# A change to a kernel

A Trainium2 kernel in raw Bass. Each change is traced through the code before it is run; then its result is given, and at the end why.

## The inputs

From the reference program:

~~~python
D_MODEL = 1024
BATCH = 1
SEQ = 1024
DEPTH = 1
MIX_WIDTH = D_MODEL
RET_WIDTH = MIX_WIDTH // 2
RET_HEADS = 4
RET_HEAD_DIM = RET_WIDTH // RET_HEADS
SB_WIDTH = MIX_WIDTH - RET_WIDTH
SB_HEADS = 8
SB_HEAD_DIM = SB_WIDTH // SB_HEADS
IN_PROJ_WIDTH = 4 * RET_WIDTH + 3 * SB_WIDTH
RET_CHUNK = 128
SB_BLOCK = 128
ROPE_BASE = 10000.0
N_EXPERTS = 32
TOP_K = 4
D_FF = D_MODEL
SWIGLU_LIMIT = 7.0
SWIGLU_ALPHA = 1.702
MOE_BLOCK = 128
EPS = 1e-6
kernel_name = "hymba_retention_stickbreaking_moe"
_drawn_inputs = setup_inputs
def setup_inputs(seed: int = 0) -> dict:
    key = jax.random.key(seed)
    ks = jax.random.split(key, 16)
    f32 = jnp.float32
    nrm = lambda k, shape, scale: jax.random.normal(k, shape, f32) * scale
    return {
        "x": nrm(ks[0], (BATCH, SEQ, D_MODEL), 1.0),
        "attn_norm_g": 1.0 + nrm(ks[1], (DEPTH, D_MODEL), 0.02),
        "w_in": nrm(ks[2], (DEPTH, D_MODEL, IN_PROJ_WIDTH), D_MODEL ** -0.5),
        "ret_norm_g": 1.0 + nrm(ks[3], (DEPTH, RET_HEADS, RET_HEAD_DIM), 0.02),
        "sb_q_norm_g": 1.0 + nrm(ks[4], (DEPTH, SB_HEAD_DIM), 0.02),
        "sb_k_norm_g": 1.0 + nrm(ks[5], (DEPTH, SB_HEAD_DIM), 0.02),
        "w_out": nrm(ks[6], (DEPTH, MIX_WIDTH, D_MODEL), MIX_WIDTH ** -0.5),
        "ffn_norm_g": 1.0 + nrm(ks[7], (DEPTH, D_MODEL), 0.02),
        "w_router": nrm(ks[8], (DEPTH, D_MODEL, N_EXPERTS), D_MODEL ** -0.5),
        "b_router": nrm(ks[9], (DEPTH, N_EXPERTS), 0.01),
        "w_gate_up": nrm(ks[10], (DEPTH, N_EXPERTS, D_MODEL, 2 * D_FF), D_MODEL ** -0.5),
        "b_gate_up": nrm(ks[11], (DEPTH, N_EXPERTS, 2 * D_FF), 0.02),
        "w_down": nrm(ks[12], (DEPTH, N_EXPERTS, D_FF, D_MODEL), D_FF ** -0.5),
        "b_down": nrm(ks[13], (DEPTH, N_EXPERTS, D_MODEL), 0.02),
    }
def setup_inputs(seed=0):
    import zlib
    import numpy as np
    out = dict(_drawn_inputs(seed))
    spreads = {}
    factors = {'sb_q_norm_g': 3.553,
     'sb_k_norm_g': 3.606,
     'b_gate_up': 5.857,
     'b_down': 6.631,
     'ret_norm_g': 3.289,
     'b_router': 3.039}
    for name, (base, spread) in spreads.items():
        noise = np.random.default_rng([zlib.crc32(name.encode()), seed]).standard_normal(out[name].shape)
        drawn = base * np.exp(spread * noise) if base else spread * noise
        out[name] = __import__('jax').numpy.asarray(drawn.astype(out[name].dtype))
    for name, factor in factors.items():
        out[name] = (out[name] * factor).astype(out[name].dtype)
    return out
~~~

## The kernel

This version passes the check below. Parts that the changes do not touch are left out, as marked.

~~~python
from contextlib import ExitStack
import numpy as np
import concourse.bass as bass
from concourse import mybir
F32 = mybir.dt.float32
U32 = mybir.dt.uint32
I32 = mybir.dt.int32
BF16 = mybir.dt.bfloat16
F32R = mybir.dt.float32r
ALU = mybir.AluOpType
ACT = mybir.ActivationFunctionType
X = mybir.AxisListType.X
P = 128
S = 1024
D = 1024
NT = S // P
KD = D // P
RH = 4
SH = 8
HD = 64
NIN = 3584
CH = 512
SL = 256
HT = NT // 2
NE = 32
OV = 32
GR = P // OV
RO = 2
CAP = 168
SLOTS = P + RO * OV
NH = 1 + RO
TOPK = 4
NB1 = -(-S // CAP) - 1
NX = TOPK * S // CAP + 1
# ... lines 35 to 40 stand in the diff
C_ID, C_ON, C_MB, C_BO, C_LS, C_CA = (P * i for i in range(6))
C_IO = 6 * P
C_I32 = C_IO + NH * P
C_TID = C_I32 + NE
C_TIL = C_TID + NT
C_GV = C_TIL + NT
C_GO = C_GV + NT * RH
C_TH = C_GO + NT * RH
C_IX = C_TH + NB1
C_SEL = C_IX + NX
C_J = C_SEL + NE + 1
C_KEEP = C_J + 1
C_N = C_KEEP + NH
# ... lines 54 to 84 left out
def layer(nc, x, attn_norm_g, w_in, ret_norm_g, sb_q_norm_g, sb_k_norm_g, w_out, ffn_norm_g,
          w_router, b_router, w_gate_up, b_gate_up, w_down, b_down, consts, rope, out):
    with ExitStack() as ctx:
# ... lines 88 to 91 left out
        def sem(name):
            return ctx.enter_context(nc.semaphore(name))
# ... lines 94 to 98 left out
        mix = sb("mix", [P, 8192])
        work = sb("work", [P, 9728])
        cst = sb("cst", [P, C_N])
        small = sb("small", [P, 1154])
        bank = [ctx.enter_context(nc.psum_tensor(f"bank{i}", [P, 512], F32)) for i in range(8)]
        xn_dram = nc.dram_tensor("xn_scratch", [S, D], F32, kind="Internal").ap()
        ident = cst[:, C_ID:C_ID + P]
        no_key = cst[:, C_MB:C_MB + P]
        block_ones = cst[:, C_BO:C_BO + P]
        before = cst[:, C_LS:C_LS + P]
        ones = cst[:, C_ON:C_ON + P]
        causal = cst[:, C_CA:C_CA + P]
        slot_at = cst[:, C_IO:C_IO + NH * P]
        expert_rows = cst[0:3 * NE, C_SEL:C_SEL + NE + 1]
        quarter = cst[:, C_J:C_J + 1]
        in_block = cst[:, C_KEEP:C_KEEP + NH]
        iota_e = cst[:, C_I32:C_I32 + NE]
        tok_id = cst[:, C_TID:C_TID + NT]
        tile_at = cst[:, C_TIL:C_TIL + NT]
        g_v = cst[:, C_GV:C_GV + NT * RH].rearrange("p (i h) -> p i h", h=RH)
        further = cst[:, C_TH:C_TH + NB1]
        iota_x = cst[:, C_IX:C_IX + NX]
        g_o = cst[:, C_GO:C_GO + NT * RH].rearrange("p (i h) -> p i h", h=RH)
        def region(t, at, *shape):
            n = int(np.prod(shape))
            v = t[:, at:at + n]
            if len(shape) == 1:
                return v
            names = "abcd"[:len(shape)]
            return v.rearrange(f"p ({' '.join(names)}) -> p {' '.join(names)}",
                               **{k: s for k, s in zip(names, shape)})
# ... lines 130 to 165 left out
        x2 = region(work, 2048, 2, D)
        xn2 = region(work, 4096, 2, D)
# ... lines 168 to 176 left out
        brt = small[:, 192:224]
        eps = small[:, 888:889]
        logits = region(small, 224, NT, NE)
# ... lines 180 to 183 left out
        f_m = region(small[:, 898:1026].bitcast(BF16), 0, NT, NE)
        before_b = small[:, 1026:1090].bitcast(BF16)
        ones_b = small[:, 1090:1154].bitcast(BF16)
        ssq2, ms2, rstd2 = small[:, 864:872], small[:, 872:880], small[:, 880:888]
# ... lines 188 to 248 left out
        e_x2 = sem("e_x2")
# ... lines 250 to 252 left out
        e_inv = sem("e_inv")
        e_norm = sem("e_norm")
        e_st = [sem(f"e_st{i}") for i in range(2)]
        e_tr = sem("e_tr")
        e_xf = sem("e_xf")
        e_log = sem("e_log")
        e_logb = sem("e_logb")
        b_ok = sem("b_ok")
        f_step = sem("f_step")
        f_exp = sem("f_exp")
        f_rank = sem("f_rank")
        it_step = sem("it_step")
        l_wrap = sem("l_wrap")
        l_pos = sem("l_pos")
# ... lines 267 to 269 left out
        bias_ok = sem("bias_ok")
        gu_in = [sem(f"gu_in{c}") for c in range(4)]
        dn_in = [sem(f"dn_in{c}") for c in range(2)]
        l_hot = sem("l_hot")
        l_id = sem("l_id")
        l_sum = sem("l_sum")
        l_keep = sem("l_keep")
        l_ok = sem("l_ok")
        g_in = sem("g_in")
# ... lines 279 to 283 left out
        m_up = sem("m_up")
        m_sig = sem("m_sig")
        m_gs = sem("m_gs")
# ... lines 287 to 292 stand in the diff
        c_lo = sem("c_lo")
        b_cast = sem("b_cast")
        b_sub = sem("b_sub")
# ... lines 296 to 353 left out
        hid = region(hx, 0, KD, SLOTS)
# ... lines 355 to 365 left out
        pos = region(hx, 6784, NT, NE + 1)
        twx = region(hx[:, 7048:7048 + NT * (NE + 1) * 3 // 2].bitcast(BF16), 0, NT, NE + 1, 3)
        tw_s = region(hx[:, 7444:7444 + NT * 5 // 2].bitcast(BF16), 0, NT, 5)
        pos_s = region(hx, 7464, NT)
        pos_t = region(small, 840, NT)
        it_base = region(hx, 7472, NI)
        it_low = region(hx, 7472 + NI, NI)
        it_f = region(hx, 7472 + 2 * NI, 2, NI)
        it_i = region(hx, 7472 + 4 * NI, 2, NI).bitcast(I32)
        btab = region(small, 224, NE, 16)
        be = region(small, 736, 16)
        l_raw = region(small, 752, NH)
        idx = small[:, 756:756 + NH].bitcast(U32)
        wsel = small[:, 760:760 + NH]
        idx_sc = small[:, 764:764 + NH].bitcast(U32)
        w_sc = small[:, 768:768 + NH]
# ... lines 382 to 401 stand in the diff
        gu_ring = region(ring, 0, KD, 2048)
        dn_ring = region(ring, 16384, KD, D)
        xr = x[0].rearrange("(i p) d -> i p d", p=P)
        outr = out[0].rearrange("(i p) d -> i p d", p=P)
        out_rows = out[0]
        out_quarters = out[0].rearrange("t (j n) -> (t j) n", j=GR)
        xn_quarters = xn_dram.rearrange("t (j n) -> (t j) n", j=GR)
# ... lines 409 to 414 left out
        def _(sp_eng):
# ... lines 416 to 453 left out
            for i in range(NT):
                e.wait_ge(e_x2, 2 * i + 2)
                e.dma_start(outr[i], x2[:, i % 2]).then_inc(e_st[i % 2], 16)
                e.wait_ge(e_norm, i + 1)
# ... lines 458 to 463 stand in the diff
                    e.wait_ge(m_gu, n * 8 + (2 * c - 6))
                    e.dma_start(gu_ring[:, :, c * 512:(c + 1) * 512], gu_r[x_e, c]).then_inc(gu_in[c], 16)
                for c in range(2):
                    e.wait_ge(m_dn, n * 2 + 2)
                    e.dma_start(dn_ring[:, :, c * 512:(c + 1) * 512], dn_r[x_e, c]).then_inc(dn_in[c], 16)
            with e.Fori(1, NE) as n:
                load_expert(n, n)
            e.wait_ge(it_step, IT_STEPS)
            more = e.value_load(it_i[0:1, 1, NI - 1:NI], min_val=0, max_val=NX - 1)
            with e.If(more > 0):
                with e.Fori(NE, more + NE) as n:
                    load_expert(n, e.value_load(it_i[0:1, 0, bass.ds(n, 1)], min_val=0, max_val=NE - 1))
        @block.gpsimd
        def _(e):
            e.dma_start(brt, b_router.to_broadcast([P, NE])).then_inc(rt_in, 16)
            e.dma_start(wr, w_router[0].rearrange("(k p) n -> p k n", p=P)).then_inc(rt_in, 16)
            for th in range(2):
                for q in range(2 * RH):
                    dst = (rqT if q < RH else rkT)[:, q % RH, :]
                    e.wait_ge(prj_free, NG // 2 * th + q + 1)
                    e.tensor_tensor(dst, dst, prj_tmp[:, q % 2], ALU.add).then_inc(rope_ok, 1)
                for c in range(HT * th, HT * (th + 1)):
# ... lines 486 to 488 left out
                    e.tensor_tensor(ob, ob, rs.unsqueeze(2).to_broadcast([P, RH, P]), ALU.mult).then_inc(r_norm, 1)
            e.wait_ge(r_mix, NT)
            e.wait_ge(prj_free, NG)
            e.memset(dv[0:1, 0], 0.0).then_inc(z_zero, 1)
            e.wait_ge(z_zero, 1)
# ... lines 494 to 502 stand in the diff
            e.wait_ge(e_log, NT)
            e.wait_ge(e_st[0], 128)
# ... lines 505 to 515 stand in the diff
                e.sem_inc(pool_go, 1)
                e.indirect_dma_start(out=out_rows, in_=y_m, in_offset=None, compute_op=ALU.add,
                                     out_offset=bass.IndirectOffsetOnAxis(ap=idx_sc[:, 0:1], axis=0)).then_inc(sc_done, 16)
                for r in range(RO):
                    e.indirect_dma_start(out=out_quarters, in_=y_o[:, r], in_offset=None, compute_op=ALU.add,
                                         out_offset=bass.IndirectOffsetOnAxis(ap=idx_sc[:, 1 + r:2 + r], axis=0))\
                        .then_inc(sc_done, 16)
            def block_dmas(n):
# ... lines 524 to 530 stand in the diff
            e.wait_ge(sc_done, 48 * NE + 48)
            e.wait_ge(g_in, 48 * (NE + 1))
            e.wait_ge(it_step, IT_STEPS)
            more = e.value_load(it_i[0:1, 1, NI - 1:NI], min_val=0, max_val=NX - 1)
            with e.If(more > 0):
                with e.Fori(NE, more + NE) as n:
                    block_dmas(n)
                    e.wait_ge(sc_done, n * 48 + 96)
                    e.wait_ge(g_in, n * 48 + 96)
                    e.sem_inc(pool_go, 1)
        @block.scalar
        def _(e):
            e.dma_start(cst[:, :], consts).then_inc(const_in, 16)
# ... lines 544 to 658 left out
            for i in range(NT):
                e.wait_ge(e_x2, 2 * i + 2)
                if i + 2 < NT:
                    e.dma_start(x_re[:, i % 2], xr[i + 2]).then_inc(xr_in[i % 2], 16)
                if i:
                    e.wait_ge(e_sq, i)
                e.activation(e_dump, x2[:, i % 2], ACT.Square, accum_out=ssq2[:, i:i + 1]).then_inc(e_sq, 1)
                e.wait_ge(e_ms, i + 1)
# ... lines 667 to 673 stand in the diff
            e.activation(f_w, f_w, ACT.Exp).then_inc(f_exp, 1)
            e.wait_ge(e_log, NT)
            e.wait_ge(e_st[0], 128)
# ... lines 677 to 682 stand in the diff
                for h in range(g, 3):
                    rows = slice(h * NE, (h + 1) * NE)
                    cp = e.activation(bias_d[rows], b_raw[rows], ACT.Copy)
                cp.then_inc(b_cast, 1)
# ... lines 687 to 700 left out
            def block_act(n):
                for f in range(KD):
# ... lines 703 to 707 left out
                    if 3 <= f < 7:
                        upper(n, f - 2)
                    e.wait_ge(m_hid, n * 8 + (f + 3))
                    e.activation(hid_hi[:, f], hid[:, f, 0:P], ACT.Copy).then_inc(h_hi, 1)
# ... lines 712 to 720 stand in the diff
                    block_act(n)
        @block.tensor
        def _(e):
            def turn_tile(i):
                e.wait_ge(a_norm, i + 1)
                for hf in range(2):
                    m = 2 * i + hf
                    if m >= 4:
                        e.wait_ge(a_hx, m - 3)
                    for q in range(4):
                        mm = e.transpose(bank[4 + m % 4][:, q * P:(q + 1) * P],
                                         x_norm[i % 2][:, (4 * hf + q) * P:(4 * hf + q + 1) * P], ident)
                    mm.then_inc(a_tr, 1)
# ... lines 734 to 736 left out
            e.transpose(bank[3][:, 0:V_N], vec_rows, cst[0:V_N, C_ID:C_ID + V_N]).then_inc(vec_tr, 1)
            def project(g):
# ... lines 739 to 743 left out
                for k in range(KD):
                    if g in (0, NG // 2) and k % 2 == 0:
                        e.wait_ge(xs_lo, 4 * u["th"] + k // 2 + 1)
                    for xs, ws in ((x_hi, w_hi), (x_lo, w_hi), (x_hi, w_lo)):
                        if u["c"] in T_CHUNKS:
                            dst, lhs, rhs = bank[g % 3][:, :], ws[b][:, k, u["s"] * P:(u["s"] + 1) * P], xs[:, k, :]
                        else:
                            dst, lhs, rhs = bank[g % 3][:, 0:SL], xs[:, k, u["s"] * P:(u["s"] + 1) * P], ws[b][:, k, :]
                        mm = e.matmul(dst, lhs, rhs, start=k == 0 and (xs is x_hi and ws is w_hi),
# ... lines 753 to 759 left out
            def retention(th, t):
                c = chunk_at(th, t - 2)
                if c is not None:
                    e.wait_ge(r_norm, c + 1)
                    e.wait_ge(r_k, HT * th + min(t, HT))
                    for h in range(RH):
                        mm = e.transpose(bank[4][:, h * P:(h + 1) * P], o_buf[:, c % 2, h * P:(h + 1) * P], ident)
                    mm.then_inc(r_tr, 1)
                c = chunk_at(th, t - 1)
                if c is not None:
# ... lines 770 to 775 left out
                    for h in range(RH):
                        o = bank[6][:, h * P:(h + 1) * P]
                        mm = e.matmul(o, s_msk[:, c % 2, h * P:(h + 1) * P], rv[:, i, h * P:(h + 1) * P],
                                      start=True, stop=c == 0)
                        if c:
                            mm = e.matmul(o, rqT[:, h, i * P:(i + 1) * P], state[:, h * P:(h + 1) * P],
                                          start=False, stop=True)
                    mm.then_inc(r_out, 1)
                    for h in range(RH):
                        mm = e.matmul(bank[7][:, h * P:(h + 1) * P], k_tok[:, c % 2, h * P:(h + 1) * P],
# ... lines 786 to 837 left out
            def turn_rest(n):
# ... lines 839 to 842 left out
                for t in range(u["n"]):
                    at = u["at"] + t * P
                    mm = e.transpose(bank[4 + n % 2][:, t * P:(t + 1) * P], rem[:, u["row"], at:at + P], ident)
                mm.then_inc(z_tr, 1)
            def values(n):
# ... lines 848 to 853 left out
                for t in range(u["n"]):
                    for m, pr in ((n, slice(0, HD)), (n + 1, slice(HD, P))):
                        h = units[m]["h"]
                        mm = e.matmul(out_bank(u)[pr, cols], dv[:, u["k0"] // P + t, h * HD:(h + 1) * HD],
# ... lines 858 to 875 left out
            def out_proj(i):
                for nh in range(2):
                    g = 2 * i + nh
                    if g >= 4:
                        e.wait_ge(e_x2, g - 3)
                    for k in range(KD):
                        if i == 0:
                            e.wait_ge(es_lo, 10 + k + 1 if nh else (2 if k == 0 else k + 3))
                        elif nh == 0 and k == 0:
                            e.wait_ge(es_lo, 18 + 2 * i)
                        tokens, cols = slice(i * P, (i + 1) * P), slice(nh * CH, (nh + 1) * CH)
                        e.matmul(bank[g % 4][:, :], mix_hi[:, k, tokens], wo_hi[:, k, cols], start=k == 0, stop=False)
                        e.matmul(bank[g % 4][:, :], mix_lo[:, k, tokens], wo_hi[:, k, cols], start=False, stop=False)
                        mm = e.matmul(bank[g % 4][:, :], mix_hi[:, k, tokens], wo_lo[:, k, cols], start=False,
# ... lines 890 to 902 stand in the diff
                if i:
                    e.wait_ge(e_logb, 6 * i - 5)
                for k in range(KD):
                    mm = e.matmul(bank[6][:, 0:NE], xfT[:, i % 2, k, :], wr[:, k, :], start=k == 0, stop=k == KD - 1)
                mm.then_inc(e_log, 1)
# ... lines 908 to 915 left out
            e.wait_ge(e_logb, 6 * NT)
            e.matmul(bank[2][:, 0:NT * NE], before_b, f_m.rearrange("p i e -> p (i e)"), start=True, stop=False,
                     skip_group_check=True)
            for j in range(NT - 1):
                n = NT - 1 - j
                mm = e.matmul(bank[2][:, (j + 1) * NE:NT * NE].rearrange("p (i e) -> p i e", e=NE), ones_b,
                              f_m[:, j:j + 1, :].to_broadcast([P, n, NE]), start=False, stop=j == NT - 2,
                              skip_group_check=True)
            for j in range(NT):
                mm = e.matmul(bank[3][:, 0:NE], ones_b, f_m[:, j, :], start=j == 0, stop=j == NT - 1)
            mm.then_inc(f_rank, 1)
            def token_list():
                for h in range(NH):
                    for i in range(NT):
                        mm = e.matmul(bank[7][:, 5 * h:5 * h + 5], hot[:, i, h * P:(h + 1) * P], tw_s[:, i, :],
                                      start=i == 0, stop=i == NT - 1)
                mm.then_inc(l_sum, 1)
            def turn_tokens():
                for m in range(2):
                    for q in range(4):
                        mm = e.transpose(bank[4 + m][:, q * P:(q + 1) * P], xg[:, (4 * m + q) * P:(4 * m + q + 1) * P], ident)
                    mm.then_inc(g_tr, 1)
                for r in range(RO):
# ... lines 939 to 953 stand in the diff
                return slice(j * OV, (j + 1) * OV)
            def down_bias(t):
                e.matmul(bank[2 + t][:, :], sel, bias_d[:, t * CH:(t + 1) * CH], start=True, stop=False,
                         skip_group_check=True)
            def over_bias():
                for r in range(RO):
                    for j in range(GR):
                        e.matmul(bank[7][quarter_rows(j), r * 2 * P:(r + 1) * 2 * P], sel[:, 0:OV],
                                 bias_d[:, j * 2 * P:(j + 1) * 2 * P], start=r == 0, stop=False, skip_group_check=True)
            def down_main(n, t, k):
# ... lines 964 to 967 left out
                for h, w in ((hid_hi, dn_hi), (hid_lo, dn_hi), (hid_hi, dn_lo)):
                    mm = e.matmul(bank[2 + t][:, :], h[:, k], w[:, t, k], start=False, stop=k == KD - 1 and w is dn_lo,
# ... lines 970 to 978 left out
            def block_matmuls(n, w, tokens):
                e.wait_ge(g_xT, n * 4 + 4)
                for f in range(KD):
# ... lines 982 to 984 left out
                    for part in range(2):
                        for k in range(KD):
                            mm = e.matmul(bank[f % 2][:, part * CAP:part * CAP + w],
# ... lines 988 to 1005 left out
                e.wait_ge(l_ok, n + 2)
# ... lines 1007 to 1013 left out
            def block_pe(n):
                tokens = e.value_load(it_i[0:1, 1, bass.ds(n, 1)], min_val=-S, max_val=S)
                def choose(widths):
# ... lines 1017 to 1019 left out
                    half = len(widths) // 2
                    with e.If(tokens <= widths[half - 1]):
                        choose(widths[:half])
# ... lines 1023 to 1031 stand in the diff
                    block_pe(n)
        @block.vector
        def _(e):
            def normalise(i):
                e.wait_ge(a_sq, i + 1)
                e.tensor_scalar(ms[:, i:i + 1], ssq[:, i:i + 1], 1.0 / D, EPS, ALU.mult, ALU.add).then_inc(a_ms, 1)
# ... lines 1038 to 1042 left out
                e.tensor_scalar(x_norm[i % 2], x_in[i % HT], rstd[:, i:i + 1], None, ALU.mult).then_inc(a_norm, 1)
            def to_raw(i):
                if i >= HT:
                    e.wait_ge(xs_lo, KD // 2)
                for hf in range(2):
                    e.wait_ge(a_tr, 2 * i + hf + 1)
# ... lines 1049 to 1072 left out
            def qk_norm(q):
                u = groups[QK[q]]
                c, th = u["c"], u["th"]
                dst = (sqT if c == 4 else skT)[:, u["row"], th * CH:(th + 1) * CH]
# ... lines 1077 to 1167 left out
            def remaining(n):
# ... lines 1169 to 1180 left out
                e.tensor_tensor_scan(rem[:, u["row"], u["at"]:u["at"] + u["w"]][:, ::-1], stick[:, n % 4, 0:u["w"]][:, ::-1],
                                     least, left, ALU.mult, with_least).then_inc(z_rem, 1)
# ... lines 1183 to 1194 left out
                        pair_low(n // PAIR + 1, (n % PAIR - 9) // 4)
                if n >= 8 and units[n - 8]["ends"] and units[n - 8]["par"] == 1:
                    chain_out(n - 8)
            e.wait_ge(z_pv, NU)
# ... lines 1199 to 1204 stand in the diff
                    g = 2 * i + nh
                    e.wait_ge(e_prj, g + 1)
                    e.tensor_tensor(x2[:, i % 2, nh * CH:(nh + 1) * CH], bank[g % 4][:, :],
                                    x_re[:, i % 2, nh * CH:(nh + 1) * CH], ALU.add).then_inc(e_x2, 1)
                e.wait_ge(e_sq, i + 1)
                e.tensor_scalar(ms2[:, i:i + 1], ssq2[:, i:i + 1], 1.0 / D, EPS, ALU.mult, ALU.add).then_inc(e_ms, 1)
                e.wait_ge(e_root, i + 1)
                e.reciprocal(rstd2[:, i:i + 1], ms2[:, i:i + 1]).then_inc(e_inv, 1)
            def scaled(i):
                for hf in range(2):
                    e.wait_ge(e_tr, 2 * i + hf + 1)
                    if i >= 2:
                        e.wait_ge(e_log, i - 1)
                    g = vecs[:, V_FG + 4 * hf:V_FG + 4 * hf + 4]
                    e.tensor_tensor(xfT[:, i % 2, 4 * hf:4 * hf + 4, :],
                                    bank[4 + hf][:, :].rearrange("p (k t) -> p k t", t=P),
# ... lines 1221 to 1227 stand in the diff
                e.max_index(top_i[:, i, :].bitcast(U32), top_v[:, i, :], logits[:, i, :]).then_inc(e_logb, 1)
                e.wait_ge(e_logb, 6 * i + 3)
                e.tensor_copy(f_i, top_i[:, i, :].bitcast(U32)).then_inc(e_logb, 1)
                e.wait_ge(e_logb, 6 * i + 4)
                e.tensor_tensor(f_a[:, i], f_i[:, 0:4].unsqueeze(2).to_broadcast([P, 4, NE]),
                                iota_e.unsqueeze(1).to_broadcast([P, 4, NE]), ALU.is_equal).then_inc(e_logb, 1)
                e.wait_ge(e_logb, 6 * i + 5)
                e.tensor_reduce(f_m[:, i, :], f_a[:, i].rearrange("p k e -> p e k"), X, ALU.add).then_inc(e_logb, 1)
            e.tensor_copy(before_b, before).then_inc(b_ok, 1)
            e.tensor_copy(ones_b, ones).then_inc(b_ok, 1)
            e.wait_ge(rt_in, 32)
            done = [0]
            def split(upto):
                for raw, upper, lower in list(split_parts())[done[0]:upto]:
                    done[0] += 1
                    e.wait_ge(es_hi, done[0])
                    e.tensor_tensor(lower, raw, upper.bitcast(F32), ALU.subtract).then_inc(es_lo, 1)
# ... lines 1245 to 1252 left out
                    best(i - 2)
            count = [0]
            def step(ins):
                count[0] += 1
# ... lines 1257 to 1270 stand in the diff
            step(e.tensor_copy(twx[:, :, 0:NE, 1], f_t))
# ... lines 1272 to 1285 stand in the diff
                first = it_base[:, bass.ds(n, 1)]
                e.tensor_scalar(pos_t, rank, first, float(S), ALU.is_lt, ALU.mult).then_inc(l_wrap, 1)
                e.wait_ge(l_wrap, n + 1)
                e.scalar_tensor_tensor(pos_s, rank, first, pos_t, ALU.subtract, ALU.add).then_inc(l_pos, 1)
                e.scalar_tensor_tensor(tw_s[:, :, 2:5], pos[:, :, bass.ds(x_e, 1)].to_broadcast([P, NT, 3]),
                                       it_low[:, bass.ds(n, 1)],
                                       twx[:, :, bass.ds(x_e, 1), :].rearrange("p i o c -> p i (o c)"), ALU.is_ge, ALU.mult)
                e.wait_ge(l_pos, n + 1)
                e.tensor_tensor(hot, pos_s.unsqueeze(2).to_broadcast([P, NT, NH * P]),
                                slot_at.unsqueeze(1).to_broadcast([P, NT, NH * P]), ALU.is_equal).then_inc(l_hot, 1)
            def list_out(n):
                sums = bank[7][:, 0:5 * NH].rearrange("p (h c) -> p h c", c=5)
                e.tensor_reduce(l_raw, sums[:, :, 0:2], X, ALU.add).then_inc(l_id, 1)
                e.tensor_reduce(wsel, sums[:, :, 2:5], X, ALU.add)
                e.wait_ge(l_id, n + 1)
                e.tensor_copy(idx[:, 0:1], l_raw[:, 0:1])
                e.tensor_scalar(idx[:, 1:NH], l_raw[:, 1:NH], float(GR), quarter, ALU.mult, ALU.add).then_inc(l_ok, 1)
            def tokens_out(m):
                if m < 2:
                    g = vecs[:, V_FG + 4 * m:V_FG + 4 * m + 4]
                    e.tensor_tensor(xT[:, 4 * m:4 * m + 4, 0:P], bank[4 + m][:, :].rearrange("p (k t) -> p k t", t=P),
                                    g.unsqueeze(2).to_broadcast([P, 4, P]), ALU.mult).then_inc(g_xT, 1)
                else:
                    r = m - 2
                    g = vecs[:, V_FG:V_FG + KD].rearrange("p (j c) -> p c j", c=2)
                    w = min(OV, CAP - P - r * OV)
                    dst = xT[:, :, P + r * OV:P + r * OV + w].rearrange("p (j c) t -> p c j t", c=2)
                    src = bank[6][:, r * 2 * P:(r + 1) * 2 * P].rearrange("p (c j t) -> p c j t", c=2, j=GR)
                    e.tensor_tensor(dst, src[:, :, :, 0:w], g.unsqueeze(3).to_broadcast([P, 2, GR, w]), ALU.mult)\
                        .then_inc(g_xT, 1)
            built = [0]
            def table(ins):
# ... lines 1318 to 1333 stand in the diff
                              bank[m][:, 0:8 * NE].rearrange("p (j e) -> p e j", e=NE)).then_inc(bias_ok, 1)
# ... lines 1335 to 1344 stand in the diff
            for s_ in (m_up, m_gs, m_hid, m_dn):
# ... lines 1346 to 1374 stand in the diff
                e.tensor_tensor(dn_lo[:, nh, k:k + 2], dn_ring[:, k:k + 2, nh * CH:(nh + 1) * CH],
                                dn_hi[:, nh, k:k + 2].bitcast(F32), ALU.subtract).then_inc(c_lo, 1)
# ... lines 1377 to 1383 stand in the diff
                e.wait_ge(m_bias, n + 1)
                for f in range(KD):
                    b = f % 2
                    e.wait_ge(m_gu, n * 8 + (f + 1))
                    e.wait_ge(m_hid, n * 8 + (f + 1))
                    e.tensor_scalar(g1[:, b], bank[b][:, 0:CAP], be[:, f:f + 1], GLIM, ALU.add, ALU.min)\
                        .then_inc(m_gate, 1)
                    e.tensor_scalar(u1[:, b], bank[b][:, CAP:2 * CAP], be[:, 8 + f:9 + f], GLIM + 1.0,
                                    ALU.add, ALU.min).then_inc(m_up, 1)
                    if f:
                        hidden_low(n, f - 1)
                    e.wait_ge(m_sig, n * 8 + (f + 1))
                    e.wait_ge(m_up, n * 8 + (f + 3))
                    e.tensor_tensor(gs[:, b], g1[:, b], sg[:, b], ALU.mult).then_inc(m_gs, 1)
                    e.wait_ge(m_gs, n * 8 + (f + 3))
                    e.scalar_tensor_tensor(hid[:, f, 0:CAP], u1[:, b], 1.0 - GLIM, gs[:, b], ALU.max, ALU.mult)\
# ... lines 1400 to 1406 stand in the diff
                        lower(n, f - 2)
                    if f == 4:
                        e.wait_ge(l_ok, n + 1)
                        e.wait_ge(m_yo, n * 4 + 4)
                        e.wait_ge(sc_done, n * 48 + 48)
                        e.tensor_copy(idx_sc, idx)
                        e.tensor_tensor(w_sc, wsel, in_block, ALU.mult).then_inc(l_keep, 1)
                        e.wait_ge(l_keep, n + 1)
                        e.wait_ge(l_sum, n + 2)
                        list_out(n + 1)
                hidden_low(n, KD - 1)
                for q in range(5, 8):
                    lower(n, q)
# ... lines 1420 to 1427 stand in the diff
                    block_dve(n, e.value_load(it_i[0:1, 0, bass.ds(n, 1)], min_val=0, max_val=NE - 1))
_INS = ["x", "attn_norm_g", "w_in", "ret_norm_g", "sb_q_norm_g", "sb_k_norm_g", "w_out", "ffn_norm_g",
        "w_router", "b_router", "w_gate_up", "b_gate_up", "w_down", "b_down"]
def kernel(**inputs):
# ... lines 1432 to 1437 left out
    args.append(nc.dram_tensor("out_x", (1, S, D), F32, kind="ExternalOutput").ap())
# ... lines 1439 to 1441 left out
~~~

## The check

Each version is built for the chip and then run in the instruction-level simulator with its race detector on. The run must end, and the outputs must be finite and agree with the reference within bounds. A version can fail by a data race, a semaphore race, a deadlock, NaN or inf, wrong values, a read of memory that it has not written, or a refusal by the build. The simulator fills memory that was never written with NaN and refuses most reads of bytes that still belong to an earlier tile.

## Change 1, to the kernel above

~~~diff
--- before.py
+++ after.py
@@ -35,6 +35,7 @@
 NI = NE + NX
 WIDTHS = (140, CAP)
 IT_STEPS = 18
+F_SPREAD = 13
 EPS = 1e-6
 GLIM = 7.0
 GALPHA = 1.702
@@ -287,6 +288,10 @@
         m_hid = sem("m_hid")
         m_dn = sem("m_dn")
         s_sel = sem("s_sel")
+        h_zero = sem("h_zero")
+        p_hot = sem("p_hot")
+        p_list = sem("p_list")
+        p_idx = sem("p_idx")
         h_hi = sem("h_hi")
         h_lo = sem("h_lo")
         c_hi = sem("c_hi")
@@ -382,20 +387,19 @@
         sel = small[:, 776:840].bitcast(BF16)[0:3 * NE]
         bias_d = cst[:, C_MB:C_MB + D // 2].bitcast(BF16)[0:3 * NE]
         hot = region(work[:, 8192:9728].bitcast(BF16), 0, NT, NH * P)
-        f_a = region(work[:, 9216:9728].bitcast(BF16), 0, NT, 4, NE)
+        f_a = region(cst[:, C_MB:C_MB + D // 2].bitcast(BF16), 0, NT, 4, NE)
         f_b = region(work, 0, NT, 4, NE)
         f_t = region(work, 1024, NT, NE)
         f_n = region(work, 1280, NT, NE)
-        f_r = region(work, 1536, NT, NE)
         f_c = region(work, 1792, NT, NE)
-        f_w = region(work, 8960, NT, 4)
-        f_s = region(work, 8992, NT)
-        f_cnt = region(work, 896, NE)
-        f_over = region(work, 928, NE)
-        f_cum = region(work, 960, NE)
-        f_prior = region(work, 992, NX)
-        f_x = region(work, 0, NX, NE)
-        f_y = region(work, 1024, NX, NE)
+        f_w = region(work, 1536, NT, 4)
+        f_s = region(work, 1568, NT)
+        f_cnt = region(mix, 7744, NE)
+        f_over = region(mix, 7776, NE)
+        f_cum = region(mix, 7808, NE)
+        f_prior = region(mix, 7840, NX)
+        f_x = region(mix, 6144, NX, NE)
+        f_y = region(mix, 6944, NX, NE)
         b_rows = region(work, 4096, 2048)[0:NE]
         b_raw = region(work, 6144, D)[0:3 * NE]
         dn_hi, dn_lo = region(work_r, 0, 2, KD, CH), region(mix_r, 0, 2, KD, CH)
@@ -458,6 +462,8 @@
                 e.dma_start(xnr[i], xn2[:, i % 2]).then_inc(e_st[i % 2], 16)
             e.wait_ge(e_prj, 2 * NT)
             for c in range(4):
+                if c == 2:
+                    e.wait_ge(g_in, 48)
                 e.dma_start(gu_ring[:, :, c * 512:(c + 1) * 512], gu_r[0, c]).then_inc(gu_in[c], 16)
             def load_expert(n, x_e):
                 for c in range(4):
@@ -494,9 +500,10 @@
             for i in range(NT):
                 e.wait_ge(z_shift[i // HT], 48)
                 e.tensor_tensor(dv[:, i], sv[:, i], dv[:, i], ALU.subtract).then_inc(z_dv, 1)
-            def gather():
+            def gather_main():
                 e.indirect_dma_start(out=xg, out_offset=None, in_=xn_dram,
                                      in_offset=bass.IndirectOffsetOnAxis(ap=idx[:, 0:1], axis=0)).then_inc(g_in, 16)
+            def gather_over():
                 for r in range(RO):
                     e.indirect_dma_start(out=xg_o[:, r], out_offset=None, in_=xn_quarters,
                                          in_offset=bass.IndirectOffsetOnAxis(ap=idx[:, 1 + r:2 + r], axis=0)).then_inc(g_in, 16)
@@ -505,11 +512,17 @@
             e.wait_ge(e_st[1], 128)
             for g in range(3):
                 e.dma_start(b_raw[g * NE:(g + 1) * NE], b_down[0]).then_inc(sc_done, 16)
-            e.wait_ge(l_ok, 1)
-            e.wait_ge(e_st[0], 128)
-            e.wait_ge(e_st[1], 128)
             e.wait_ge(e_prj, 16)
-            gather()
+            e.memset(hid, 0.0).then_inc(h_zero, 1)
+            e.wait_ge(p_idx, 1)
+            gather_main()
+            e.wait_ge(p_idx, 2)
+            gather_over()
+            e.wait_ge(g_in, 48)
+            for g in range(1, 3):
+                e.wait_ge(b_cast, g)
+                rows = slice(0, 3 * NE) if g == 1 else slice(2 * NE, 3 * NE)
+                e.tensor_tensor(b_raw[rows], b_raw[rows], bias_d[rows], ALU.subtract).then_inc(b_sub, 1)
             def add_rows(n):
                 e.wait_ge(l_keep, n + 1)
                 e.wait_ge(m_yo, n * 4 + 8)
@@ -524,7 +537,8 @@
                 e.wait_ge(l_ok, n + 2)
                 e.wait_ge(sc_done, n * 48 + 48)
                 e.sem_inc(pool_go, 1)
-                gather()
+                gather_main()
+                gather_over()
                 add_rows(n)
             with e.Fori(0, NE) as n:
                 block_dmas(n)
@@ -667,7 +681,6 @@
                 e.activation(ms2[:, i:i + 1], ms2[:, i:i + 1], ACT.Sqrt).then_inc(e_root, 1)
                 e.wait_ge(e_inv, i + 1)
                 if i >= 2:
-                    e.wait_ge(e_tr, 2 * (i - 1))
                     e.wait_ge(e_st[i % 2], 32 * (i // 2))
                 e.activation(xn2[:, i % 2], x2[:, i % 2], ACT.Copy, scale=rstd2[:, i:i + 1]).then_inc(e_norm, 1)
             e.wait_ge(f_step, 1)
@@ -677,6 +690,7 @@
             e.wait_ge(e_st[1], 128)
             e.dma_start(b_rows, b_gate_up[0]).then_inc(bias_in, 16)
             e.wait_ge(sc_done, 48)
+            e.wait_ge(f_step, F_SPREAD)
             e.activation(bias_d, b_raw, ACT.Copy).then_inc(b_cast, 1)
             for g in range(1, 3):
                 e.wait_ge(b_sub, g)
@@ -712,9 +726,9 @@
                 for q in range(5, 8):
                     upper(n, q)
                 weigh_rows(n)
-            e.wait_ge(it_step, IT_STEPS)
             with e.Fori(0, NE) as n:
                 block_act(n)
+            e.wait_ge(it_step, IT_STEPS)
             more = e.value_load(it_i[0:1, 1, NI - 1:NI], min_val=0, max_val=NX - 1)
             with e.If(more > 0):
                 with e.Fori(NE, more + NE) as n:
@@ -890,13 +904,13 @@
                                       stop=k == KD - 1)
                     mm.then_inc(e_prj, 1)
             def turn(i):
-                e.wait_ge(e_norm, i + 1)
+                e.wait_ge(e_x2, 2 * i + 2)
                 for hf in range(2):
                     if i:
                         e.wait_ge(e_xf, 2 * i - 1 + hf)
                     for q in range(4):
                         k = 4 * hf + q
-                        mm = e.transpose(bank[4 + hf][:, q * P:(q + 1) * P], xn2[:, i % 2, k * P:(k + 1) * P], ident)
+                        mm = e.transpose(bank[4 + hf][:, q * P:(q + 1) * P], x2[:, i % 2, k * P:(k + 1) * P], ident)
                     mm.then_inc(e_tr, 1)
             def route(i):
                 e.wait_ge(e_xf, 2 * i + 2)
@@ -939,15 +953,24 @@
                     for c in range(2):
                         mm = e.transpose(bank[6][:, (2 * r + c) * P:(2 * r + c + 1) * P], xg_o[:, r, c * P:(c + 1) * P], ident)
                     mm.then_inc(g_tr, 1)
-            e.wait_ge(l_hot, 1)
-            token_list()
+            def first_rows(h, dst):
+                for i in range(NT):
+                    mm = e.matmul(dst, hot[:, i, h * P:(h + 1) * P], tw_s[:, i, 0:2], start=i == 0, stop=i == NT - 1)
+                return mm
+            e.wait_ge(p_hot, 1)
+            first_rows(0, bank[7][:, 0:2]).then_inc(p_list, 1)
+            e.wait_ge(p_hot, NH)
+            for r in range(RO):
+                mm = first_rows(1 + r, bank[6][:, 2 * r:2 * r + 2])
+            mm.then_inc(p_list, 1)
             e.wait_ge(bias_in, 16)
             e.wait_ge(e_x2, 16)
             for j in range(16):
                 mm = e.transpose(bank[j // 8][:, (j % 8) * NE:(j % 8 + 1) * NE],
                                  b_rows[:, (j % 8) * 256 + j // 8:(j % 8) * 256 + 256:2], cst[0:NE, C_ID:C_ID + NE])
             mm.then_inc(bias_tr, 1)
-            e.wait_ge(bias_ok, 3)
+            e.wait_ge(l_hot, 1)
+            token_list()
             e.wait_ge(g_in, 48)
             turn_tokens()
             def quarter_rows(j):
@@ -1023,9 +1046,11 @@
                     with e.Else():
                         choose(widths[half:])
                 choose(WIDTHS)
+            e.wait_ge(bias_ok, 3)
             e.wait_ge(it_step, 1)
             with e.Fori(0, NE) as n:
                 block_pe(n)
+            e.wait_ge(it_step, IT_STEPS)
             more = e.value_load(it_i[0:1, 1, NI - 1:NI], min_val=0, max_val=NX - 1)
             with e.If(more > 0):
                 with e.Fori(NE, more + NE) as n:
@@ -1199,6 +1224,7 @@
             def residual(i):
                 e.wait_ge(xr_in[i % 2], 16 * (i // 2 + 1))
                 if i >= 2:
+                    e.wait_ge(e_tr, 2 * (i - 1))
                     e.wait_ge(e_norm, i - 1)
                     e.wait_ge(e_st[i % 2], 32 * (i // 2))
                 for nh in range(2):
@@ -1221,7 +1247,9 @@
                                     g.unsqueeze(2).to_broadcast([P, 4, P]), ALU.mult).then_inc(e_xf, 1)
             def best(i):
                 e.wait_ge(e_log, i + 1)
-                e.tensor_tensor(logits[:, i, :], bank[6][:, 0:NE], brt, ALU.add).then_inc(e_logb, 1)
+                e.wait_ge(e_inv, i + 1)
+                e.scalar_tensor_tensor(logits[:, i, :], bank[6][:, 0:NE], rstd2[:, i:i + 1], brt, ALU.mult, ALU.add)\
+                    .then_inc(e_logb, 1)
                 e.wait_ge(e_logb, 6 * i + 1)
                 e.max(top_v[:, i, :], logits[:, i, :]).then_inc(e_logb, 1)
                 e.wait_ge(e_logb, 6 * i + 2)
@@ -1257,14 +1285,38 @@
                 ins.then_inc(f_step, 1)
                 e.wait_ge(f_step, count[0])
             wide = [P, NT, 4, NE]
+            three = [P, NT, NE]
+            rank = bank[2][:, 0:NT * NE].rearrange("p (i e) -> p i e", e=NE)
             e.wait_ge(e_logb, 6 * NT)
             step(e.tensor_tensor(f_w, top_v[:, :, 0:4], top_v[:, :, 0:1].to_broadcast([P, NT, 4]), ALU.subtract))
+            step(e.tensor_scalar(f_n, f_m, -1.0, 1.0, ALU.mult, ALU.add))
+            e.tensor_copy(tw_s[:, :, 0], tile_at)
+            e.tensor_copy(tw_s[:, :, 1], tok_id[:, 0:1].to_broadcast([P, NT]))
+            def first_hot(h):
+                e.tensor_tensor(hot[:, :, h * P:(h + 1) * P], pos_s.unsqueeze(2).to_broadcast([P, NT, P]),
+                                slot_at[:, h * P:(h + 1) * P].unsqueeze(1).to_broadcast([P, NT, P]), ALU.is_equal)\
+                    .then_inc(p_hot, 1)
+            e.wait_ge(f_rank, 1)
+            step(e.tensor_copy(f_cnt, bank[3][:, 0:NE]))
+            step(e.tensor_scalar(pos_t, tok_id, f_cnt[:, 0:1], None, ALU.add))
+            step(e.scalar_tensor_tensor(pos_t, rank[:, :, 0], -2.0, pos_t, ALU.mult, ALU.add))
+            step(e.tensor_tensor(pos_t, pos_t, f_n[:, :, 0], ALU.mult))
+            step(e.tensor_tensor(pos_s, rank[:, :, 0], pos_t, ALU.add))
+            first_hot(0)
+            first_hot(1)
+            e.wait_ge(p_list, 1)
+            step(e.tensor_reduce(l_raw[:, 0:1], bank[7][:, 0:2], X, ALU.add))
+            e.tensor_copy(idx[:, 0:1], l_raw[:, 0:1]).then_inc(p_idx, 1)
+            first_hot(2)
+            e.wait_ge(p_list, 2)
+            step(e.tensor_reduce(l_raw[:, 1:NH], bank[6][:, 0:2 * RO].rearrange("p (r c) -> p r c", c=2), X, ALU.add))
+            e.tensor_scalar(idx[:, 1:NH], l_raw[:, 1:NH], float(GR), quarter, ALU.mult, ALU.add).then_inc(p_idx, 1)
             e.wait_ge(f_exp, 1)
             step(e.tensor_reduce(f_s, f_w, X, ALU.add))
             step(e.reciprocal(f_s, f_s))
             step(e.tensor_tensor(f_w, f_w, f_s.unsqueeze(2).to_broadcast([P, NT, 4]), ALU.mult))
             step(e.tensor_tensor(f_b, f_a, f_w.unsqueeze(3).to_broadcast(wide), ALU.mult))
-            three = [P, NT, NE]
+            assert count[0] == F_SPREAD
             step(e.tensor_reduce(f_t, f_b.rearrange("p i k e -> p i e k"), X, ALU.add))
             step(e.tensor_copy(twx[:, :, 0:NE, 0], f_t))
             step(e.tensor_tensor(f_t, f_t, twx[:, :, 0:NE, 0], ALU.subtract))
@@ -1272,14 +1324,11 @@
             step(e.tensor_tensor(f_t, f_t, twx[:, :, 0:NE, 1], ALU.subtract))
             step(e.tensor_copy(twx[:, :, 0:NE, 2], f_t))
             step(e.memset(twx[:, :, NE, :], 0.0))
-            e.wait_ge(f_rank, 1)
-            step(e.tensor_copy(f_r, bank[2][:, 0:NT * NE].rearrange("p (i e) -> p i e", e=NE)))
-            step(e.tensor_tensor(f_c, bank[3][:, 0:NE].unsqueeze(1).to_broadcast(three),
-                                 tok_id.unsqueeze(2).to_broadcast(three), ALU.add))
-            step(e.scalar_tensor_tensor(f_c, f_r, -2.0, f_c, ALU.mult, ALU.add))
-            step(e.tensor_scalar(f_n, f_m, -1.0, 1.0, ALU.mult, ALU.add))
+            e.tensor_copy(tw_s[:, :, 2:5], twx[:, :, 0, :]).then_inc(l_hot, 1)
+            step(e.tensor_tensor(f_c, f_cnt.unsqueeze(1).to_broadcast(three), tok_id.unsqueeze(2).to_broadcast(three), ALU.add))
+            step(e.scalar_tensor_tensor(f_c, rank, -2.0, f_c, ALU.mult, ALU.add))
             step(e.tensor_tensor(f_c, f_c, f_n, ALU.mult))
-            step(e.tensor_tensor(pos[:, :, 0:NE], f_r, f_c, ALU.add))
+            step(e.tensor_tensor(pos[:, :, 0:NE], rank, f_c, ALU.add))
             step(e.tensor_copy(pos[:, :, NE:NE + 1], tok_id.unsqueeze(2)))
             def list_hot(n, x_e):
                 rank = pos[:, :, bass.ds(x_e, 1)].rearrange("p i o -> p (i o)")
@@ -1318,16 +1367,9 @@
                 built[0] += 1
                 ins.then_inc(it_step, 1)
                 e.wait_ge(it_step, built[0])
-            e.tensor_copy(f_cnt, bank[3][:, 0:NE])
-            e.tensor_copy(tw_s[:, :, 0], tile_at)
-            e.tensor_copy(tw_s[:, :, 1], tok_id[:, 0:1].to_broadcast([P, NT]))
             e.memset(it_base, 0.0)
             e.memset(it_low, 0.0)
-            table(e.tensor_copy(it_i[:, 1, 0:NE], bank[3][:, 0:NE]))
-            list_hot(0, 0)
-            e.wait_ge(l_sum, 1)
-            list_out(0)
-            e.memset(hid, 0.0)
+            table(e.tensor_copy(it_i[:, 1, 0:NE], f_cnt))
             e.wait_ge(bias_tr, 1)
             for m in range(2):
                 e.tensor_copy(btab[:, :, 8 * m:8 * m + 8],
@@ -1335,10 +1377,11 @@
             e.wait_ge(bias_ok, 2)
             e.tensor_scalar(btab[:, :, 8:16], btab[:, :, 8:16], 1.0, None, ALU.add).then_inc(bias_ok, 1)
             e.wait_ge(bias_ok, 3)
-            for g in range(1, 3):
-                e.wait_ge(b_cast, g)
-                rows = slice(0, 3 * NE) if g == 1 else slice(2 * NE, 3 * NE)
-                e.tensor_tensor(b_raw[rows], b_raw[rows], bias_d[rows], ALU.subtract).then_inc(b_sub, 1)
+            e.wait_ge(l_sum, 1)
+            e.tensor_reduce(wsel, bank[7][:, 0:5 * NH].rearrange("p (h c) -> p h c", c=5)[:, :, 2:5], X, ALU.add)\
+                .then_inc(l_ok, 1)
+            for s_ in (l_wrap, l_pos, l_id):
+                e.sem_inc(s_, 1)
             for m in range(4):
                 e.wait_ge(g_tr, m + 1 if m < 2 else 4)
                 tokens_out(m)
@@ -1346,29 +1389,35 @@
                 e.sem_inc(s_, 2)
             e.sem_inc(m_yo, 4)
             grid = [P, NX, NE]
-            few = region(work, 0, NE, NB1)
-            table(e.tensor_tensor(few, f_cnt.unsqueeze(2).to_broadcast([P, NE, NB1]),
-                                  further.unsqueeze(1).to_broadcast([P, NE, NB1]), ALU.is_gt))
-            table(e.tensor_reduce(f_over, few, X, ALU.add))
-            table(e.tensor_tensor_scan(f_cum, ones[:, 0:NE], f_over, 0.0, ALU.mult, ALU.add))
-            table(e.tensor_tensor(f_x, f_cum.unsqueeze(1).to_broadcast(grid), iota_x.unsqueeze(2).to_broadcast(grid),
-                                  ALU.is_le))
-            table(e.tensor_reduce(it_f[:, 0, NE:NI], f_x, X, ALU.add))
-            table(e.tensor_tensor(f_y, f_x, f_over.unsqueeze(1).to_broadcast(grid), ALU.mult))
-            table(e.tensor_reduce(f_prior, f_y, X, ALU.add))
-            table(e.tensor_tensor(f_prior, iota_x, f_prior, ALU.subtract))
-            table(e.tensor_scalar(it_low[:, NE:NI], f_prior, float(CAP), float(CAP), ALU.mult, ALU.add))
-            table(e.tensor_copy(it_base[:, NE:NI], it_low[:, NE:NI]))
-            table(e.tensor_tensor(f_x, it_f[:, 0, NE:NI].unsqueeze(2).to_broadcast(grid),
-                                  iota_e.unsqueeze(1).to_broadcast(grid), ALU.is_equal))
-            table(e.tensor_tensor(f_y, f_x, f_cnt.unsqueeze(1).to_broadcast(grid), ALU.mult))
-            table(e.tensor_reduce(f_prior, f_y, X, ALU.add))
-            table(e.tensor_tensor(it_f[:, 1, NE:NI], f_prior, it_base[:, NE:NI], ALU.subtract))
-            table(e.tensor_copy(it_f[:, 1, NI - 1:NI], f_cum[:, NE - 1:NE]))
-            table(e.tensor_copy(it_f[:, 0, 0:NE], iota_e))
-            e.tensor_copy(it_i[:, 0, :], it_f[:, 0, :])
-            table(e.tensor_copy(it_i[:, 1, NE:NI], it_f[:, 1, NE:NI]))
-            assert built[0] == IT_STEPS
+            few = region(mix, 6144, NE, NB1)
+            def table_part(f):
+                if f == 0:
+                    table(e.tensor_tensor(few, f_cnt.unsqueeze(2).to_broadcast([P, NE, NB1]),
+                                          further.unsqueeze(1).to_broadcast([P, NE, NB1]), ALU.is_gt))
+                    table(e.tensor_reduce(f_over, few, X, ALU.add))
+                    table(e.tensor_tensor_scan(f_cum, ones[:, 0:NE], f_over, 0.0, ALU.mult, ALU.add))
+                elif f == 2:
+                    table(e.tensor_tensor(f_x, f_cum.unsqueeze(1).to_broadcast(grid), iota_x.unsqueeze(2).to_broadcast(grid),
+                                          ALU.is_le))
+                    table(e.tensor_reduce(it_f[:, 0, NE:NI], f_x, X, ALU.add))
+                elif f == 3:
+                    table(e.tensor_tensor(f_y, f_x, f_over.unsqueeze(1).to_broadcast(grid), ALU.mult))
+                elif f == 4:
+                    table(e.tensor_reduce(f_prior, f_y, X, ALU.add))
+                    table(e.tensor_tensor(f_prior, iota_x, f_prior, ALU.subtract))
+                    table(e.tensor_scalar(it_low[:, NE:NI], f_prior, float(CAP), float(CAP), ALU.mult, ALU.add))
+                    table(e.tensor_copy(it_base[:, NE:NI], it_low[:, NE:NI]))
+                elif f == 5:
+                    table(e.tensor_tensor(f_x, it_f[:, 0, NE:NI].unsqueeze(2).to_broadcast(grid),
+                                          iota_e.unsqueeze(1).to_broadcast(grid), ALU.is_equal))
+                    table(e.tensor_tensor(f_y, f_x, f_cnt.unsqueeze(1).to_broadcast(grid), ALU.mult))
+                elif f == 6:
+                    table(e.tensor_reduce(f_prior, f_y, X, ALU.add))
+                    table(e.tensor_tensor(it_f[:, 1, NE:NI], f_prior, it_base[:, NE:NI], ALU.subtract))
+                    table(e.tensor_copy(it_f[:, 1, NI - 1:NI], f_cum[:, NE - 1:NE]))
+                    table(e.tensor_copy(it_f[:, 0, 0:NE], iota_e))
+                    e.tensor_copy(it_i[:, 0, :], it_f[:, 0, :])
+                    table(e.tensor_copy(it_i[:, 1, NE:NI], it_f[:, 1, NE:NI]))
             def lower(n, q):
                 nh, k = q // 4, q % 4 * 2
                 e.wait_ge(c_hi, n * 8 + (q + 1))
@@ -1377,7 +1426,7 @@
             def hidden_low(n, f):
                 e.wait_ge(h_hi, n * 8 + (f + 1))
                 e.tensor_tensor(hid_lo[:, f], hid[:, f, 0:P], hid_hi[:, f].bitcast(F32), ALU.subtract).then_inc(h_lo, 1)
-            def block_dve(n, x_e):
+            def block_dve(n, x_e, x_next=None, opening=False):
                 e.wait_ge(m_dn, n * 2 + 2)
                 e.tensor_copy(sel, expert_rows[:, bass.ds(x_e, 1)].to_broadcast([3 * NE, P])).then_inc(s_sel, 1)
                 e.tensor_copy(be, btab[:, bass.ds(x_e, 1), :].rearrange("p o j -> p (o j)")).then_inc(m_bias, 1)
@@ -1400,7 +1449,11 @@
                         .then_inc(m_hid, 1)
                     if f == 1:
                         e.wait_ge(l_sum, n + 1)
-                        list_hot(n + 1, e.value_load(it_i[0:1, 0, bass.ds(n + 1, 1)], min_val=0, max_val=NE))
+                        if x_next is None:
+                            x_next = e.value_load(it_i[0:1, 0, bass.ds(n + 1, 1)], min_val=0, max_val=NE)
+                        list_hot(n + 1, x_next)
+                    if opening:
+                        table_part(f)
                     if f == 3:
                         lower(n, 0)
                     if 3 <= f < 7:
@@ -1420,8 +1473,12 @@
                 for m in range(4):
                     e.wait_ge(g_tr, n * 4 + (m + 5 if m < 2 else 8))
                     tokens_out(m)
-            with e.Fori(0, NE) as n:
-                block_dve(n, n)
+            e.wait_ge(h_zero, 1)
+            block_dve(0, 0, 1, True)
+            assert built[0] == IT_STEPS
+            with e.Fori(1, NE - 1) as n:
+                block_dve(n, n, n + 1)
+            block_dve(NE - 1, NE - 1)
             more = e.value_load(it_i[0:1, 1, NI - 1:NI], min_val=0, max_val=NX - 1)
             with e.If(more > 0):
                 with e.Fori(NE, more + NE) as n:
~~~

### Trace

**Step 1. Hunks in order.**
- `F_SPREAD = 13`; four new semaphores `h_zero`, `p_hot`, `p_list`, `p_idx`.
- `f_a` moves to `cst` from `C_MB`; `f_w`, `f_s` move to `work` 1536 and 1568; `f_r` goes; the table buffers move to `mix` 6144 to 7865.
- SP: `gu_ring` chunk 2 waits `g_in` 48.
- Pool: `gather` is split, `hid` memset arrives, waits become `p_idx`, the `b_sub` subtractions arrive.
- ACT: the `e_tr` wait goes; `f_step` 13 is added before `bias_d`; the `it_step` wait moves behind the first loop.
- PE: `turn` reads `x2`; `first_rows` uses banks 7 and 6; `token_list` moves; `bias_ok` 3 moves; a second `it_step` wait.
- DVE: `residual` waits `e_tr`; `best` scales by `rstd2`; list 0 is built early; the item table spreads over block 0; blocks 0 and 31 are peeled.

**Step 2. Router on unnormalised rows.** `turn(i)` now waits `e_x2` 2i+2, so both halves of `x2[:, i % 2]` are written. Can `residual(i)` overwrite a slot still being transposed? It waits `e_tr` 2(i-1). For i=2 that is 2, both halves of `turn(0)`; for i=7 it is 12, `turn(5)`. The slot is free. ACT's dropped `e_tr` wait guarded `xn2`, which PE no longer reads; its `e_st` wait stays. In `best`, (x2·g)·wr times `rstd2` plus `brt` equals the former logits, and `e_wait_ge`-style ordering is the line `e.wait_ge(e_inv, i + 1)`. One PSUM input and SBUF scalars are legal operands.

Could the new wait close a cycle? `turn(i-2)` needs `e_xf` up to 2(i-2), which is `scaled(i-3)`. The order of calls on PE and DVE is left out; with `scaled` trailing `residual` by one or two tiles, as `best(i - 2)` suggests, it comes earlier. No cycle shows.

**Step 3. `f_a` in `cst`.** It holds 8·4·32 = 1024 bf16, 512 words: `no_key`, `block_ones`, `before`, `causal`. Is any of these read after `best(0)`? `before` is copied to `before_b` on the same queue earlier, and the rank matmul uses `before_b`. The mask users belong to phases ahead of `out_proj`; `best(0)` waits `e_log`, behind PE's whole earlier stream. `ident` and `ones` lie outside.

The other end: ACT writes `bias_d` onto the same words. The last read of `f_a` is the `f_b` product. Counting steps: `f_w` 1, `f_n` 2, `f_cnt` 3, `pos_t` 4 to 6, `pos_s` 7, `l_raw` 8 and 9, `f_s` 10 and 11, `f_w` 12, `f_b` 13. `e.wait_ge(f_step, F_SPREAD)` therefore follows completion of the reader, and the assertion holds.

**Step 4. List 0.** Formerly `first` and `it_low` were 0, so `pos_s` was the rank of expert 0 and `tw_s` columns 2:5 were `twx` unmasked. The new lines compute rank + (count + token − 2·rank)·(1 − m), the same value. Each intermediate goes through `step`, which waits for it.

`first_hot(0)` raises `p_hot` to 1 after the `tw_s` 0:2 copies, earlier on the strict FIFO. Every byte read by `first_rows(0)` is written. `p_hot` 3 covers the other thirds. Bank 7 receives group 0, DVE reads it after `p_list` 1, while PE moves to bank 6: different banks, so no collision of the kind the Trainium skill's PSUM page describes. Bank 6's last reader was `best(7)`, closed by `e_logb` 48. The second group's `start` in bank 6 clears bits but not the data of the finished group.

**Step 5. Later use of banks 7, 6, 2 and 3.** `token_list` writes bank 7 after `l_hot` 1, issued behind DVE's read of bank 7. `turn_tokens` writes bank 6 after `g_in` 48, which needs `p_idx` 2, behind the bank 6 read.

`rank` is now read from bank 2 directly up to the `pos` step. Can `down_bias` overwrite it? PE waits `bias_ok` 3 before the loop, and those increments come after the `pos` steps. The `wsel` reduce of bank 7 comes after `bias_ok` 3, so that wait does not cover it. However, `block_matmuls` waits `g_xT` 4, issued after it, and the bias matmuls need `sel`, which `block_dve(0)` writes later still. The exact call place of `over_bias` is left out.

**Step 6. Counters of list 0.** `l_ok` gets 1 from the `wsel` reduce, `l_hot` 1 from the `tw_s` copy, `l_sum` 1 from PE. `l_wrap`, `l_pos`, `l_id` get 1 by `sem_inc`. In block 0, `list_hot(1)` raises `l_wrap` to 2 and waits for 2; `list_out(1)` does so with `l_id`. Totals agree through block 31.

**Step 7. Pool.** Is `hid` (1536 words of `hx`) free at the memset? `e_log` 8 and `e_prj` 16 finish PE's router and projection reads; other tenants of `hx` are in lines left out. DVE's first write to `hid` follows `h_zero`. The gathers read `xn_dram` after both `e_st` reach 128, which is 4 tiles × 2 stores × 16. `idx` is next written in block 0 at f=4, behind `g_tr`, behind `g_in` 48.

`b_sub`: ACT casts (1), Pool subtracts rows 0:96 (1), ACT casts 32:96 (2), Pool subtracts 64:96 (2). Each turn waits on the other engine, and Pool's own read-after-write passes through `b_cast` 2. All operands are SBUF.

**Step 8. Is there a waiting circle?** PE: `p_hot`, `bias_in`, `l_hot`, `g_in`. DVE: `p_list`, `f_exp`, `bias_tr`, `l_sum`, `g_tr`. `f_exp` needs only step 1; `bias_in` follows it on ACT; `bias_tr` needs `bias_in`; `g_in` needs `p_idx` 2, given before `f_exp` is awaited. ACT's step 13 needs its own earlier `f_exp`. SP's `g_in` 48 needs no weight. The chain is acyclic.

**Step 9. Table during block 0.** Counts: 1 beforehand, then f=0: 3, f=2: 2, f=3: 1, f=4: 4, f=5: 2, f=6: 5, giving 18 = `IT_STEPS`. SP, Pool, ACT and PE wait 18 before `more`; PE's loop reads only `it_i` entries 0 to 31, complete at step 1.

`dn_lo` covers all of `mix`: do `lower` writes hit table buffers? q=4 ends at 5120; q=6 takes 6144 to 7168 and q=7 takes 7168 to 8192, both after the f loop, while the table ends at f=6. `f_y` ends at 7744, where `f_cnt` begins; `f_prior` ends at 7865.

ACT's dropped `it_step` wait guarded `work` 0 to 2048 against `dn_hi`. Those readers (`f_b`, `f_t`, `f_n`, `f_c`, `f_w`, `f_s`) all finish through `step` before block 0, and ACT's waits on `m_hid` 3 put `upper` behind the f=0 write of `hid` in DVE's first block for the visible calls.

**Step 10. Peeled blocks.** Block 0 passes 1 and the middle loop passes n+1; block 31 passes None and loads `it_i[0, 0, 32]`, written in block 0. `hot` is at `work` 8192 to 9728, and the old `f_w` and `f_a` there are gone, so the early write destroys nothing printed.

**Step 11. Weighing.** No fault is found on the printed lines. The riskiest new access is `f_a` sharing bytes with `bias_d`, closed by `e.wait_ge(f_step, F_SPREAD)`; next is the table in `mix`, closed by `lower` 6 and 7 following the f loop. Residual doubt lies in the unseen tenants of `hx` and the unseen call order on PE. The forecast is that the version passes.

Verdict before the run: it passes the check (chance of passing: 86 in 100).

### Result

The version passed the check.

## Why change 1 passed

A near version failed with a data race:

~~~text
RaceCondition: Single-core race (core 0)
WRITE(work) without proper synchronization with prior op WRITE(work) which is Activation instruction #412, but this WRITE is only synchronized with Activation instructions through #410.
Prior Instruction I-1568 : ACT Activation wait:S[f_step]>=1 out=[dt.float32@work_set+8960:[[9728, 128], [1, 32]]] in=[dt.float32@work_set+8960:[[9728, 128], [1, 32]], 0, 1, 0] func=ActivationFunctionType.Exp  update:S[f_exp]++1
[cut]
~~~

From that version to this one:

~~~diff
--- before.py
+++ after.py
@@ -36,4 +36,5 @@
 WIDTHS = (140, CAP)
 IT_STEPS = 18
+F_SPREAD = 13
 EPS = 1e-6
 GLIM = 7.0
@@ -387,11 +388,11 @@
         bias_d = cst[:, C_MB:C_MB + D // 2].bitcast(BF16)[0:3 * NE]
         hot = region(work[:, 8192:9728].bitcast(BF16), 0, NT, NH * P)
-        f_a = region(work[:, 9216:9728].bitcast(BF16), 0, NT, 4, NE)
+        f_a = region(cst[:, C_MB:C_MB + D // 2].bitcast(BF16), 0, NT, 4, NE)
         f_b = region(work, 0, NT, 4, NE)
         f_t = region(work, 1024, NT, NE)
         f_n = region(work, 1280, NT, NE)
         f_c = region(work, 1792, NT, NE)
-        f_w = region(work, 8960, NT, 4)
-        f_s = region(work, 8992, NT)
+        f_w = region(work, 1536, NT, 4)
+        f_s = region(work, 1568, NT)
         f_cnt = region(mix, 7744, NE)
         f_over = region(mix, 7776, NE)
@@ -518,4 +519,5 @@
             e.wait_ge(p_idx, 2)
             gather_over()
+            e.wait_ge(g_in, 48)
             for g in range(1, 3):
                 e.wait_ge(b_cast, g)
@@ -689,4 +691,5 @@
             e.dma_start(b_rows, b_gate_up[0]).then_inc(bias_in, 16)
             e.wait_ge(sc_done, 48)
+            e.wait_ge(f_step, F_SPREAD)
             e.activation(bias_d, b_raw, ACT.Copy).then_inc(b_cast, 1)
             for g in range(1, 3):
@@ -1314,4 +1317,5 @@
             step(e.tensor_tensor(f_w, f_w, f_s.unsqueeze(2).to_broadcast([P, NT, 4]), ALU.mult))
             step(e.tensor_tensor(f_b, f_a, f_w.unsqueeze(3).to_broadcast(wide), ALU.mult))
+            assert count[0] == F_SPREAD
             step(e.tensor_reduce(f_t, f_b.rearrange("p i k e -> p i e k"), X, ALU.add))
             step(e.tensor_copy(twx[:, :, 0:NE, 0], f_t))
~~~

The easiest place to break is `hot`, now written before the softmax weights are finished. `hot` takes `work` words 8192 to 9728; each tile has 192 words and each `first_hot` third 64. Word 8960 is 768 words in, the start of tile 4's third 0.

In the near version `f_w` lay there, 32 words. The message's prior write is the in-place Exp at `work_set+8960`. The unnamed later write is likely `first_hot(0)`, issued before `e.wait_ge(f_exp, 1)`, so nothing orders it after the Exp.

This version removes the overlap: `f_w = region(work, 1536, NT, 4)` takes 1536 to 1568, the place of the dropped `f_r`. `f_a` left 9216 to 9728 too; there `first_hot` would have overwritten it before the `f_b` product (not run). Its new place in `cst` is shared with `bias_d`, and ACT's `e.wait_ge(f_step, F_SPREAD)` holds that cast until step 13, the `f_b` product.

In the kernel before the change the overlap was harmless: `list_hot(0, 0)` stood after the `f_exp` wait and after `f_b` on the vector queue. The rule, from the message and the code: two engines' writes to the same bytes need a wait between them.

On a chip. No chip run of this version is shown, and a pass in the simulator leaves that open.

The trace in hindsight. The forecast was right. Step 10 decided it: `hot` at 8192 to 9728 and "the old `f_w` and `f_a` there are gone", the overlap the near version raced on; step 3 closed the move's price with the count of 13. Step 11 ranked the `f_a` and `bias_d` sharing first, whereas the near run failed on `f_w` under `hot`. Recounted: 13 steps, table 1+3+2+1+4+2+5 = 18, `f_y` end 6944+800 = 7744. Steps 2, 5, 7 and 9 leaned on left-out lines (call order, `over_bias`, tenants of `hx`, hidden `upper` calls); the pass settles those doubts for the simulator only.

To carry over. When a write is moved ahead of a wait, list every buffer aliased to its bytes and check that each one's last access, on other engines too, is still ordered before it; do the same for the place an evicted buffer moves to.
